# Modulated transformer block: rotary attention, output projection and squared-ReLU feed-forward

A Trainium2 kernel in Tile, and a series of changes to it. Each change is traced through the code, then its result is given.

A `Stream` keeps one queue `S.q` of 128 × 2048 tiles, loaded by the sync engine into five `raw` slots, with three more early on. Entries without a `use` are weights, split into F32R high and low halves that `S.main()` hands out by count; the others are modulation chunks whose `step` runs matmuls into PSUM or a VectorE reduce. After attention and the output projection, the 16 passes of `W1A` multiply the `w1a` tiles by `h2`, whose groups come from `ff_input` after `ff_columns` has formed scale and shift. Each row product of `m_ff` is copied by `out` into the single slot of `mrow` and transposed later by `columns`. Tile orders the engines; slots and PSUM banks go to the tiles of a tag in code order.

## The inputs

The reference program's inputs, by name, type and shape:

~~~text
x: float32 [1, 256, 2048]
c: float32 [1, 2048]
positions: int32 [1, 256]
attn_w_qkv: float32 [1, 2048, 3072]
attn_b_qkv: float32 [1, 3072]
attn_sink: float32 [1, 32]
attn_w_o: float32 [1, 2048, 2048]
attn_b_o: float32 [1, 2048]
mlstm_w_in: float32 [0, 2048, 6160]
mlstm_b_in: float32 [0, 6160]
mlstm_norm_w: float32 [0, 2048]
mlstm_w_o: float32 [0, 2048, 2048]
mlstm_b_o: float32 [0, 2048]
mod_w: float32 [1, 2048, 12288]
mod_b: float32 [1, 12288]
mlp_w1: float32 [1, 2048, 8192]
mlp_b1: float32 [1, 8192]
mlp_w2: float32 [1, 8192, 2048]
mlp_b2: float32 [1, 2048]
ln_mix_g: float32 [1, 2048]
ln_mix_b: float32 [1, 2048]
ln_mlp_g: float32 [1, 2048]
ln_mlp_b: float32 [1, 2048]
~~~

## The kernel

This version passes the check below. Parts that the changes do not touch are left out, as marked.

~~~python
import math
from contextlib import ExitStack
import numpy as np
import concourse.bass as bass
import concourse.tile as tile
from concourse import mybir
from concourse._compat import with_exitstack
from concourse.masks import make_identity
F32 = mybir.dt.float32
F32R = mybir.dt.float32r
I32 = mybir.dt.int32
AF = mybir.ActivationFunctionType
OP = mybir.AluOpType
AX = mybir.AxisListType
PSUM = bass.MemoryType.PSUM
D = 2048
S = 256
NT = S // 128
NK = D // 128
QKV = 3072
FF = 8192
DH = 64
NH = 32
ALPHA = 2.0 ** 0.25
LN_EPS = 1e-5
NEG = -1.0e30
BLK = 4
PRE = 2
OUT_AT = 5
X_AT = 11
SLOT_FILL = (1, 1, 1, 1, 1, 1, 1, 2, 2, 2, 2, 2, 2, 2, 2, 2, 2, 2, 2, 2, 1, 0, 0)
MIXG = (1,) * 16
MIXP = tuple(int(k < 4 or k % 2) for k in range(16))
FFG = (4, 4, 4, 4)
FFP = (2, 2, 4, 0)
GMP = 1
CORD = [4, 0, 5, 1, 2, 3]
UNITS = [(k, p) for k in range(NK) for p in range(3)]
RAWS = 5
MORE = 3
NHIGH = 5
NLOW = 5
VECS = 2
def mod_chunks():
    out = []
    for which, sizes, prods in (("m", MIXG, MIXP), ("f", FFG, FFP)):
        k0 = 0
        for nk, p in zip(sizes, prods):
            out += [("w" + which, p, k0, i) for i in range(2 * p)]
            out += [("c" + which, n, k, 0) for k in range(k0 + p, k0 + nk) for n in range(2)]
            k0 += nk
    for which, p in (("m", GMP), ("f", 0)):
        out += [("rg" + which, h, i, 0) for h in range(p) for i in range(8)]
        out += [("cg" + which, 0, k, 0) for k in range(8 * p, NK)]
    return {c: i for i, c in enumerate(out)}
MODS = mod_chunks()
SEQ = [(0, [1, 2]), (1, [3]), (2, []), ((0, 3), [4]), ((0, 4), [5]), (3, [6]), (4, [7]), (5, []),
       ((1, 3), [8]), ((1, 4), [9]), (6, [10]), (7, [11]), (8, [12]), ((2, 3), [13]),
       (9, [14]), (10, [15]), (11, [])]
XK = {0: 2, 2: 2, 4: 4, 8: 4, 12: 4}
def first_loads():
    out = [("m", 0, 0), ("m", 0, 1)]
    for n, ks in SEQ:
        out.append(("w", n))
        out += [("m", k, i) for k in ks for i in range(2)]
    return out
def first_order():
    cost = dict(gP=1.1, gD=2.37, r=.27, c=.3, a=.16, H=.55, T=.42, S=.42, h=1.0, l=1.18, u=1.37, e=.6, sp=.85, cp=.6)
    ops = {}
    def op(key, eng, after, rank, kind=None):
        ops[key] = eng, cost[kind or key[0]], after, rank
# ... lines 72 to 87 left out
    for n, _ in SEQ:
        q = type(n) is tuple
        for x in range(2):
            h, l = ("h", n, x), ("l", n, x)
            op(h, "ACT", [("w", n)] + [("h",) + v for v in halves[-1:]], 1)
            op(l, "DVE", [h] + [("l",) + v for v in halves[-1:]], 1)
            if len(halves) >= NHIGH:
                ops[h][2].append(freed[len(halves) - NHIGH])
            if len(halves) >= NLOW:
                ops[l][2].append(freed[len(halves) - NLOW])
            halves.append((n, x))
            freed.append(("u", n, 2 + x if q else 2 * x + 1))
# ... lines 100 to 116 left out
    while ops:
        while len(land) < len(loads) and slots:
            v = loads[len(land)]
            d = 2.47 * (1 + XK.get(v[1], 0) / 4 * (v[0] == "m" and v[2] == 0 and v[1] > 0))
            at = max(at, slots.pop(0) + 2.6) + d
# ... lines 122 to 139 left out
        done[key] = eng, t + d
        out.append((t, len(out), key))
        if key in frees:
            slots.append(t + d)
    return [key for _, _, key in sorted(out)]
ORDER_ONLY = mybir.DependencyInfo(mybir.DependencyClass.NoSync, mybir.DependencyReason.DATA)
@with_exitstack
def hybrid_kernel(ctx: ExitStack, tc: tile.TileContext, a, out: bass.AP):
    nc = tc.nc
    cst = ctx.enter_context(tc.tile_pool(name="cst", bufs=1))
    sml = ctx.enter_context(tc.tile_pool(name="sml", bufs=4))
    raws = ctx.enter_context(tc.tile_pool(name="raws", bufs=RAWS))
    whp = ctx.enter_context(tc.tile_pool(name="whp", bufs=NHIGH))
    wlp = ctx.enter_context(tc.tile_pool(name="wlp", bufs=NLOW))
    gen = ctx.enter_context(tc.tile_pool(name="gen", bufs=20))
    psum = ctx.enter_context(tc.tile_pool(name="psum", bufs=8, space=PSUM))
    def bank(name="pa"):
        return psum.tile([128, 512], F32, name=name, tag="bank")
    dram = ctx.enter_context(tc.tile_pool(name="dram", bufs=1, space=bass.MemoryType.DRAM))
    early = ExitStack()
    ctx.push(early.__exit__)
    raws2 = early.enter_context(tc.tile_pool(name="raws2", bufs=MORE))
    more = []
    def g4b(dt=F32):
        if not more:
            early.close()
            more.append(ctx.enter_context(tc.tile_pool(name="gen2", bufs=2 * MORE)))
        return more[0].tile([128, 1024], dt, tag="g4b", name="g4b")
    def g4(dt=F32):
        return gen.tile([128, 1024], dt, tag="g4", name="g4")
    def f32(x):
        return x.bitcast(F32)
    cT = cst.tile([128, NK], F32, name="cT")
    nc.sync.dma_start(cT, a["cT"])
    pack = cst.tile([128, 274], F32, name="pack")
# ... lines 175 to 179 left out
    ident = cst.tile([128, 128], F32, name="ident")
# ... lines 181 to 184 left out
    eps = cst.tile([128, 1], F32, name="eps")
    nc.vector.memset(eps, LN_EPS)
    both = cst.tile([128, 2], F32, name="both")
# ... lines 188 to 191 left out
    nsnk = cst.tile([128, NH], F32, name="nsnk")
    nc.vector.tensor_scalar_mul(nsnk, snk, -1.0)
    cact = cst.tile([128, NK], F32, name="cact")
# ... lines 195 to 197 left out
    def masks():
        msk = cst.tile([128, NT, NT * 128], F32, name="msk")
        nc.gpsimd.memset(msk, 0.0)
        nc.gpsimd.affine_select(out=msk[:, 0, 128:], in_=msk[:, 0, 128:], compare_op=OP.is_ge, fill=NEG, base=0,
                                pattern=[[-1, 128]], channel_multiplier=1)
        nc.gpsimd.affine_select(out=msk[:, 1, :128], in_=msk[:, 1, :128], compare_op=OP.is_ge, fill=NEG, base=0,
                                pattern=[[1, 128]], channel_multiplier=-1)
        return msk
    trig = cst.tile([128, 2, 3, NT, 32], F32, name="trig")
    def rotary_tables():
        tmp = g4()
        posf = cst.tile([128, NT], F32, name="posf")
# ... lines 210 to 245 left out
        def split():
            nc.vector.tensor_copy(hl, raw[:, :512])
            nc.vector.tensor_sub(hl[32:32 + m], raw[32:32 + m, :512], f32(hl[32:32 + m]))
            nc.scalar.copy(sel, one)
        def add(ps, c):
            nc.tensor.matmul(ps, sel[:, c * 128:c * 128 + 128], hl, start=False, stop=True)
        return split, add
    def bias_all(src, b):
        for h in range(2):
            nc.gpsimd.dma_start(b[h], src[:, h * 1024:h * 1024 + 1024].partition_broadcast(128))
        return lambda c: b[c // 2][:, (c % 2) * 512:(c % 2) * 512 + 512]
    cb = cst.tile([128, D], F32, name="cb")
    class Stream:
        def __init__(self):
# ... lines 260 to 270 left out
            self.side = {}
        def plan(self, src, use=None, kept=0):
            self.q.append((src, use, kept))
        def loads(self):
            while len(self.raw) < len(self.q) and self.free:
                if len(self.raw) in self.side:
                    self.side.pop(len(self.raw))()
                self.home.append(self.free.pop(0))
                r = self.home[-1].tile([128, 2048], F32, name="raw")
                nc.sync.dma_start(r, self.q[len(self.raw)][0])
                self.raw.append(r)
        def freed(self, n):
            if self.deep or self.home[n] is raws:
                self.free.append(self.home[n])
        def pinned(self, i):
            if self.pin:
                tc.keep_in_program_order(i)
        def low(self):
            n = len(self.ls)
            r, kept = self.src[n]
            l = (g4, g4b)[kept - 1](F32R) if kept else wlp.tile([128, 1024], F32R, name="wl")
            self.pinned(nc.vector.tensor_sub(l, r, f32(self.hs[n])))
            self.ls.append(l)
            if n % 2:
                self.freed(self.of[n])
        def pump(self, vecs, must=0):
            while len(self.ls) < must or self.at < len(self.q):
                self.loads()
                n = len(self.hs)
                if len(self.ls) < n - 1 and len(self.ls) - self.used < self.nl or len(self.ls) < min(must, n):
                    self.low()
                    continue
                if self.at >= len(self.q) or self.at == self.stop:
                    return
                assert self.at < len(self.raw)
                src, use, kept = self.q[self.at]
                if use is not None:
# ... lines 308 to 316 left out
                h = (g4, g4b)[kept - 1](F32R) if kept else whp.tile([128, 1024], F32R, name="wh")
# ... lines 318 to 323 left out
        def half(self, at):
            n = len(self.hs)
            h = whp.tile([128, 1024], F32R, name="wh")
            s = self.raw[at][:, n % 2 * 1024:n % 2 * 1024 + 1024]
            self.pinned(nc.scalar.copy(h, s))
            self.hs.append(h)
            self.src.append((s, 0))
            self.of.append(at)
        def take(self, at):
            self.q[at][1](self.raw[at])
            self.freed(at)
        def passed(self, loads, chunks):
            self.at, self.im, self.used = loads, chunks, 2 * chunks
        def main(self):
            i = self.im
            self.pump(self.pace, 2 * i + 2)
            self.im += 1
            return self.halves(i)
        def halves(self, i):
            h, l = self.hs[2 * i:2 * i + 2], self.ls[2 * i:2 * i + 2]
            def at(x):
                return lambda k, n=512: x[k * n // 1024][:, k * n % 1024:k * n % 1024 + n]
            return at(h), at(l)
        def done(self, go=True):
            self.used += 1
            if go:
                self.pump(self.pace)
        def vecs(self, n):
            for _ in range(n):
                self.loads()
                if self.q[self.at][1] is None:
                    break
                self.q[self.at][1](self.raw[self.at])
                self.at += 1
                self.freed(self.at - 1)
            self.loads()
    S = Stream()
    class Mod:
        def __init__(self, chunks, width):
            self.chunks = chunks
            self.pairs = width == 64
            self.w = 128 if self.pairs else width
            self.kc = 2048 // (4 * width)
            self.n = len(chunks)
            self.i = 0
            self.first = True
            self.at = None
        def plan(self, i):
            S.plan(a["mod"][self.chunks[i]], self.step)
        def quad(self, lhsT, rhs, stop):
            w = self.w
            for j in range(4):
                i = nc.tensor.matmul(self.ps[32 * j:32 * j + 32, :w], lhsT[j] if type(lhsT) is list else lhsT,
                                     rhs[j], start=self.first, stop=stop)
                if j == 0:
                    S.pinned(i)
                    if S.behind and S.prev is not None:
                        tc.add_manual_dep(i.ins, S.prev.name, ORDER_ONLY, reason="behind")
            self.first = False
# ... lines 383 to 400 left out
        def out(self):
            self.r = sml.tile([128, 256], F32, name="mrow", bufs=1)
            S.pinned(nc.scalar.copy(self.r[:, :self.w], self.ps[:, :self.w]))
    class Col:
        def __init__(self, chunk, dst):
            self.chunk, self.dst = chunk, dst
        def plan(self, i):
            S.plan(a["mod"][self.chunk], self.step)
        def step(self, raw):
            S.pinned(nc.vector.tensor_tensor_reduce(out=raw, in0=raw, in1=cb, scale=1.0, scalar=0.0,
                                                    op0=OP.mult, op1=OP.add, accum_out=self.dst))
    class Group:
        def __init__(self, which, k0, nk, p, mb, dst):
            self.k0, self.nk, self.p, self.mb, self.dst = k0, nk, p, mb, dst
            self.m = Mod([MODS["w" + which, p, k0, i] for i in range(2 * p)], 64 * p) if p else None
            rows = [(self.m, i) for i in range(2 * p)]
            cols = [(Col(MODS["c" + which, n, k, 0], dst[:, n, k:k + 1]), 0)
                    for k in range(k0 + p, k0 + nk) for n in range(2)]
            self.set(rows, cols)
        def set(self, rows, cols):
            self.todo = []
            while rows or cols:
                if rows:
                    self.todo.append(rows.pop(0))
                if cols:
                    self.todo.append(cols.pop(0))
            self.n, self.planned = len(self.todo), 0
        def plan(self, n=1):
            for _ in range(n):
                if self.planned < self.n:
                    m, i = self.todo[self.planned]
                    m.plan(i)
                    self.planned += 1
        def columns(self):
# ... lines 435 to 442 left out
            if self.m.pairs:
                nc.tensor.matmul(pt[:, :2], r[:, :128], both, start=True, stop=True)
                v = pt[:, :2].rearrange("p (n k) -> p n k", n=2)
            elif p == 2:
                nc.tensor.transpose(pt[:, :128], r[:, :128], ident)
                v = pt[:, :128].rearrange("p (n k q) -> p n k q", n=2, k=2)[:, :, :, 0]
            else:
                for h in range(2):
                    nc.tensor.transpose(pt[:, h * 128:h * 128 + 128], r[:, h * 128:h * 128 + 128], ident)
                v = pt[:, :256].rearrange("p (h j q) -> p j h q", h=2, j=4)[:, :, :, 0]
                for n in range(2):
                    d, b = (u[:, n, k0:k0 + 4].rearrange("p (j h) -> p j h", j=2) for u in (self.dst, self.mb))
                    nc.vector.tensor_tensor(d, v[:, 2 * n:2 * n + 2], b, op=OP.add)
                return
            nc.vector.tensor_tensor(self.dst[:, :, k0:k0 + p], v, self.mb[:, :, k0:k0 + p], op=OP.add)
        def turned(self):
            self.pt = self.m.ps[:, 128:130]
            S.pinned(nc.tensor.matmul(self.pt, self.m.r[:, :128], both, start=True, stop=True))
        def added(self):
            k = slice(self.k0, self.k0 + 1)
            d, b = self.dst[:, :, k], self.mb[:, :, k]
            v = self.pt.rearrange("p (n k) -> p n k", n=2) if self.p else d
            S.pinned(nc.vector.tensor_tensor(d, v, b, op=OP.add))
    class Gate(Group):
        def __init__(self, which, p, gb):
            self.row = dram.tile([1, D], F32, name="row" + which)
            rows, cols, self.p, self.gb = [], [], p, gb
            self.ms = []
            for h in range(p):
                m = Mod([MODS["rg" + which, h, i, 0] for i in range(8)], 256)
                m.out = lambda m=m, h=h: self.rows(m, h)
                self.ms.append(m)
                rows += [(m, i) for i in range(8)]
            self.col = cst.tile([128, NK], F32, name="col" + which)
            cols = [(Col(MODS["cg" + which, 0, k, 0], self.col[:, k:k + 1]), 0)
                    for k in range(8 * p, NK)]
            self.set(rows, cols)
        def rows(self, m, h):
            pt = bank("pt")
            r = sml.tile([128, 256], F32, name="mrow", bufs=1)
            nc.scalar.copy(r, m.ps[:, :256])
            for x in range(2):
                nc.tensor.transpose(pt[:, x * 128:x * 128 + 128], r[:, x * 128:x * 128 + 128], ident)
            v = pt[:, :256].rearrange("p (x j q) -> p j x q", x=2, j=4)[:, :, :, 0]
            d = self.col[:, 8 * h:8 * h + 8].rearrange("p (j x) -> p j x", j=4)
            b = self.gb[:, 8 * h:8 * h + 8].rearrange("p (j x) -> p j x", j=4)
            nc.vector.tensor_tensor(d, v, b, op=OP.add)
        def spread(self, g):
            d, b = self.col[:, 8 * self.p:], self.gb[:, 8 * self.p:]
            nc.vector.tensor_tensor(d, d, b, op=OP.add)
            pt = bank("pt")
            nc.tensor.matmul(pt[:NK, :128], self.col, ident, start=True, stop=True)
            r = sml.tile([NK, 128], F32, name="grow", bufs=1)
            nc.scalar.copy(r, pt[:NK, :128])
            nc.gpsimd.dma_start(self.row.rearrange("o (k n) -> (o k) n", k=NK), r)
            for h in range(2):
                nc.gpsimd.dma_start(g[h], self.row[:, h * 1024:h * 1024 + 1024].partition_broadcast(128))
            return lambda c: g[c // 2][:, (c % 2) * 512:(c % 2) * 512 + 512]
    def groups(which, sizes, prods, mb, dst):
        out, k0 = [], 0
        for nk, p in zip(sizes, prods):
            out.append(Group(which, k0, nk, p, mb, dst))
            k0 += nk
        return out
    modm = cst.tile([128, 2, NK], F32, name="modm")
    modf = cst.tile([128, 2, NK], F32, name="modf")
    m_mix = groups("m", MIXG, MIXP, modmb, modm)
    m_ff = groups("f", FFG, FFP, modfb, modf)
    m_gm = Gate("m", GMP, gateb[:, 0])
    m_gf = Gate("f", 0, gateb[:, 1])
    LATE = [(3, 3), (2, 4), (3, 4)] + [(g, 5) for g in range(4)]
    wq = lambda g, p: S.plan(a["wqkv"][12 + (p - 3) * 4 + g])
    FIRST = first_loads()
    for v in FIRST:
        if v[0] == "m":
            if v[1] in XK and v[1] and v[2] == 0:
                S.side[len(S.q)] = lambda k=v[1]: load_x(k)
            m_mix[v[1]].plan()
        elif type(v[1]) is tuple:
            wq(*v[1])
        else:
            S.plan(a["wqkv"][v[1]])
    late = [m_gm, m_ff[0], m_ff[1], m_ff[2]]
    lp = [0]
    def plan_late(n):
        for _ in range(n):
            while lp[0] < len(late) and late[lp[0]].planned == late[lp[0]].n:
                lp[0] += 1
            if lp[0] < len(late):
                late[lp[0]].plan()
    OUTS = [(c, j) for j in range(4) for c in range(4)]
    for n in range(-PRE, OUT_AT + 16):
        plan_late(SLOT_FILL[n + PRE])
        if n == X_AT:
            S.side[len(S.q)] = lambda: load_rows()
        if n + PRE < len(LATE):
            wq(*LATE[n + PRE])
        elif n >= OUT_AT:
            S.plan(a["wo"][OUTS[n - OUT_AT]])
    S.stop = len(S.q)
    W1_FILL = [1, 1, 1, 0, 1, 1, 1, 3, 0, 0, 0, 0, 0, 0, 0, 0]
    W1A = [(kg, fq) for p in ((0, 1), (2, 3)) for q in ((0, 1), (2, 3)) for kg in p for fq in q]
    S.plan(a["w1a"][W1A[0]])
    plan_late(4)
    for n, (kg, fq) in enumerate(W1A):
        left = [m.n - m.planned for m in m_ff]
        for _ in range(max(W1_FILL[n], left[2] if n == 6 else 0, left[2] + left[3] if n == 8 else 0)):
            m_ff[2 if m_ff[2].planned < m_ff[2].n else 3].plan()
        if n:
            S.plan(a["w1a"][kg, fq])
    NF = FF // 128 // BLK
    for blk in range(BLK):
        for f in range(NF):
            if blk:
                if blk == 1 and f % 2:
                    if f == 1:
                        first_gf = len(S.q)
                    m_gf.plan()
                S.plan(a["w1b"][(blk - 1) * NF + f])
        for c in range(4):
            for kg in range(4):
                if blk == 1 and kg % 2:
                    m_gf.plan()
                S.plan(a["w2"][blk, c, kg], None, max(kg - 1, 0) if blk == BLK - 1 and c == 3 else 0)
    acc, xts, held, xs = {}, {}, {}, []
    def part(tiles, t, c):
        return tiles[c][:, t * 512:t * 512 + 512]
    def mm3(ps, xh, xl, wh, wl, start, stop):
        S.pinned(nc.tensor.matmul(ps, xh, wh, start=start, stop=False))
        nc.tensor.matmul(ps, xh, wl, start=False, stop=False)
        S.prev = nc.tensor.matmul(ps, xl, wh, start=False, stop=stop).ins
    def load_x(k0):
        nk = XK[k0]
        xt = g4()
        (nc.sync if k0 else nc.scalar).dma_start(xt[:, :nk * 256].rearrange("p (k t) -> p k t", k=nk),
                                                 a["xT"][:, k0:k0 + nk])
        for k in range(nk):
            xts[k0 + k] = xt[:, k * 256:k * 256 + 256]
    def load_rows():
        for c in range(4):
            xs.append(g4())
            nc.sync.dma_start(xs[c].rearrange("p (t n) -> p t n", t=NT), a["x"][:, :, c * 512:c * 512 + 512])
    def part_of(k, x):
        if k // 4 not in held:
            held[k // 4] = g4(F32R), g4(F32R)
        return held[k // 4][x][:, k % 4 * 256:k % 4 * 256 + 256]
    def modulated(x, k):
        sc, sh = modm[:, 0, k:k + 1], modm[:, 1, k:k + 1]
        if x == "H":
            S.pinned(nc.scalar.activation(part_of(k, 0), xts[k], AF.Identity, scale=sc, bias=sh))
        elif x == "T":
            full[k] = sml.tile([128, 512], F32, name="xm", tag="t2", bufs=3)[:, :256]
            S.pinned(nc.vector.tensor_scalar(full[k], xts[k], sc, sh, op0=OP.mult, op1=OP.add))
        else:
            S.pinned(nc.vector.tensor_sub(part_of(k, 1), full.pop(k), f32(part_of(k, 0))))
            xts.pop(k)
    full = {}
    half = {}
    def evict(c, pss):
        new = c not in acc
        if new:
            acc[c] = (g4b if late_tiles else g4)()
        for t in range(NT):
            bq(pss[t], c)
            add_part(pss[t], t, c, new)
    def banks():
        return [bank() for _ in range(NT)]
    sums = [banks() for _ in range(3)]
    gv = bank("gv")
    for k, m in enumerate(m_mix):
        if m.m is not None:
            m.m.at = lambda k=k: gv[:, k // 2 % 2 * 256:k // 2 % 2 * 256 + 256]
    def unit(wh, wl, n, i):
        k, p = UNITS[4 * n + i]
        hh, hl = held[k // 4]
        for t in range(NT):
            s = slice(k % 4 * 256 + t * 128, k % 4 * 256 + t * 128 + 128)
            mm3(sums[p][t], hh[:, s], hl[:, s], wh(i), wl(i), k == 0, False)
        if k == NK - 1:
            evict(CORD[p], sums[p])
    quarter_of = {}
    def quarter(wh, wl, g, p, i):
        hh, hl = held[g]
        t = i // 2
        if i % 2 == 0:
            quarter_of[g, p, t] = bank()
        for k in (i % 2 * 2, i % 2 * 2 + 1):
            s = slice(k * 256 + t * 128, k * 256 + t * 128 + 128)
            mm3(quarter_of[g, p, t], hh[:, s], hl[:, s], wh(k), wl(k), k == 0, k == 3)
    def spread(c):
        if c == 0:
            spread_to.append(bank())
        ps = spread_to[0]
        for k in range(4):
            kt = 4 * c + k
            i = nc.tensor.matmul(ps[:, k * 128:k * 128 + 128], cact[:, kt:kt + 1].to_broadcast([128, 128]), ident,
                                 start=True, stop=True)
            if k == 0:
                S.pinned(i)
    spread_to = []
    late_tiles = []
    def add_part(ps, t, c, new):
        d = acc[c][:, t * 512:t * 512 + 512]
        if new:
            S.pinned(nc.scalar.copy(d, ps))
        else:
            S.pinned(nc.vector.tensor_add(d, d, ps))
    BEGIN = [(3, 3), (2, 4), (0, 5)]
    def qkv(g, p):
        hh, hl = held[g]
# ... lines 653 to 667 left out
    def run(gen, mid=()):
        next(gen)
        for f in mid:
            f()
        for _ in gen:
            pass
    def idle(n):
        ps = bank()
        for _ in range(n):
            tc.keep_in_program_order(nc.tensor.matmul(
                ps, onesr, onesr[:, None, :].to_broadcast([128, 4, 128]), start=True, stop=True))
# ... lines 679 to 688 left out
    for op, *v in first_order():
# ... lines 690 to 726 left out
        S.loads()
    S.passed(len(FIRST), len(SEQ))
    S.pin = S.deep = False
    S.pace = VECS
    def rope(c, which):
        A, B = acc[c], (g4b if late_tiles else g4)()
        Av = A.rearrange("p (t h d) -> p t h d", t=NT, h=8)
        Bv = B.rearrange("p (t h d) -> p t h d", t=NT, h=8)
        def tab(n):
            return trig[:, which, n, :, None, :].to_broadcast([128, NT, 8, 32])
# ... lines 737 to 745 left out
    def whole(gen):
        for A in gen:
            pass
        return A
    def heads_T(A):
        out = g4()
        for pr in range(2):
            pt = bank("pt")
            for i in range(2):
                for t in range(NT):
                    c = t * 512 + (pr * 2 + i) * 128
                    nc.tensor.transpose(pt[:, i * 256 + t * 128:i * 256 + t * 128 + 128], A[:, c:c + 128], ident)
            nc.scalar.copy(out[:, pr * 512:pr * 512 + 512], pt)
        return out
    qA, qT, PS, PP, PT, oT, ys = {}, {}, {}, {}, {}, {}, {}
    def scores(n):
# ... lines 762 to 770 left out
        P = g4()
        nm = sml.tile([128, 4], F32, name="nm")
# ... lines 773 to 779 left out
        es = sml.tile([128, 4], F32, name="es")
        nc.vector.tensor_add(es, nm, snk[:, hs])
        sm = sml.tile([128, 4], F32, name="sm")
# ... lines 783 to 789 left out
    def normalise(n):
        P, sm, es = PS.pop(n)
        rs = sml.tile([128, 4], F32, name="rs")
        nc.vector.tensor_add(rs, sm, es)
        if n == 15:
            warm = sml.tile([128, 4], F32, name="warm")
            nc.scalar.activation(warm, rs, AF.Sqrt)
        nc.vector.reciprocal(rs, rs)
        for r in range(4):
            v = P[:, r * 256:r * 256 + 256]
            nc.scalar.activation(v, v, AF.Copy, scale=rs[:, r:r + 1])
        PP[n] = P
    def probs_T(n):
        P = PP.pop(n)
        pT = g4()
        for kt in range(NT):
            pt = bank("pt")
            for r in range(4):
                nc.tensor.transpose(pt[:, r * 128:r * 128 + 128],
                                    P[:, r * 256 + kt * 128:r * 256 + kt * 128 + 128], ident)
            nc.scalar.copy(pT[:, kt * 512:kt * 512 + 512], pt)
        PT[n] = pT
# ... lines 812 to 826 left out
    def add_gated(ps, t, c, gt, stats):
        tmp = sml.tile([128, 512], F32, name="tmp", tag="t2", bufs=3)
        z = part(xs, t, c)
        nc.vector.tensor_tensor(tmp, ps, gt(c), op=OP.mult)
        nc.vector.tensor_add(z, z, tmp)
        nc.vector.bn_stats(stats[t][:, c], z)
    def norm_scalars(st):
        mv = sml.tile([128, 2], F32, name="mv")
        nc.vector.bn_aggr(mv, st)
        ve = sml.tile([128, 1], F32, name="ve")
        nc.vector.tensor_scalar_add(ve, mv[:, 1:2], LN_EPS)
        sd = sml.tile([128, 1], F32, name="sd")
        nc.scalar.activation(sd, ve, AF.Sqrt)
        r0 = sml.tile([128, 1], F32, name="r0")
        nc.vector.reciprocal(r0, sd)
        q = sml.tile([128, 1], F32, name="qq")
# ... lines 843 to 847 left out
    def normed(c, t):
        mv, rstd = sc[t]
        z = part(xs, t, c)
        if t and c == 0:
            nm = sml.tile([128, 1], F32, name="nmr")
            nc.vector.scalar_tensor_tensor(nm, mv[:, 0:1], -1.0, rstd, op0=OP.mult, op1=OP.mult)
            sc.append(nm)
        if t:
            tc.keep_in_program_order(nc.scalar.activation(z, z, AF.Identity, scale=rstd, bias=sc[2]))
        else:
            tc.keep_in_program_order(nc.vector.tensor_scalar(z, z, mv[:, 0:1], rstd, op0=OP.subtract, op1=OP.mult))
# ... lines 859 to 863 left out
        def step(t, rs):
            for r in rs:
                s = slice(t * 512 + r * 128, t * 512 + r * 128 + 128)
                mm3(pss[t], oh[:, s], ol[:, s], wh(r), wl(r), r == 0, r == 3)
# ... lines 868 to 901 left out
    def project_0(c):
        for t in range(NT):
            y, z = part(ys, t, c), part(xs, t, c)
            nc.vector.tensor_mul(y, y, g1(c))
            nc.vector.scalar_tensor_tensor(z, z, ALPHA, y, op0=OP.mult, op1=OP.add)
    a2 = cst.tile([128, NK], F32, name="a2")
    b2 = cst.tile([128, NK], F32, name="b2")
    def ff_columns(g):
        m_ff[g].columns()
        s = slice(4 * g, 4 * g + 4)
        scf, shf = modf[:, 0], modf[:, 1]
        nc.vector.tensor_mul(a2[:, s], lnT[:, 0, s], scf[:, s])
        nc.vector.tensor_mul(b2[:, s], lnT[:, 1, s], scf[:, s])
        nc.vector.tensor_add(b2[:, s], b2[:, s], shf[:, s])
# ... lines 916 to 921 left out
    kT = kT[0]
    qT[0] = heads_T(qA[0])
    def mids(n):
        out = []
        if 0 < n <= 16:
            out.append(lambda: probs_T(n - 1))
        if n < 16:
            out.append(lambda: normalise(n))
        return out
    todo = []
    S.behind = True
    for n in range(OUT_AT + 16):
        j, i = n // 4, n % 4
        if n < 16:
            scores(n)
        for f in todo:
            f()
        todo = []
        if n == 3:
            assert all(h is raws for h in S.home[S.at:]), "an early buffer is still in use"
            late_tiles.append(1)
        w = iter(())
        if n + PRE < len(LATE):
            w = qkv(*LATE[n + PRE])
        elif n >= OUT_AT:
            if n == OUT_AT:
                bo = bias_all(a["bo"], [g4b(), g4b()])
            w = project(*OUTS[n - OUT_AT])
        mid = mids(n)
        if j < 3:
            if i == 2:
                turn = rope(j + 1, 1)
                mid += [lambda: next(turn), lambda: next(turn)]
            if i == 3:
                mid.append(lambda: qA.__setitem__(j + 1, next(turn)))
                mid.append(lambda: qT.__setitem__(j + 1, heads_T(qA[j + 1])))
        next(w, None)
        for f in mid:
            f()
        next(w, None)
        if 0 < n <= 16 and n % 2 == 0:
            todo.append(values(n - 1))
        if n == 11:
            g1 = m_gm.spread([g4(), g4()])
            st = [sml.tile([128, 4, 6], F32, name=f"st{t}", bufs=2) for t in range(NT)]
        if n == 17:
            ff_columns(0)
    def ff_input(g):
        both, hf = [g4(F32R), g4(F32R)], g4()
        for kp in range(2):
            pt = bank("pt")
            for i in range(2):
                k = 4 * g + 2 * kp + i
                for t in range(NT):
                    nc.tensor.transpose(pt[:, i * 256 + t * 128:i * 256 + t * 128 + 128],
                                        part(xs, t, k // 4)[:, (k % 4) * 128:(k % 4) * 128 + 128], ident)
            for i in range(2):
                k = 4 * g + 2 * kp + i
                s = slice((2 * kp + i) * 256, (2 * kp + i) * 256 + 256)
                hh, hl = (both[kp][:, i * 512 + x * 256:i * 512 + x * 256 + 256] for x in range(2))
                nc.scalar.activation(hh, pt[:, i * 256:i * 256 + 256], AF.Identity,
                                     scale=a2[:, k:k + 1], bias=b2[:, k:k + 1])
                if i:
                    nc.scalar.activation(hf[:, s], pt[:, i * 256:i * 256 + 256], AF.Identity,
                                         scale=a2[:, k:k + 1], bias=b2[:, k:k + 1])
                else:
                    nc.vector.tensor_scalar(hf[:, s], pt[:, i * 256:i * 256 + 256], a2[:, k:k + 1],
                                            b2[:, k:k + 1], op0=OP.mult, op1=OP.add)
                nc.vector.tensor_sub(hl, hf[:, s], f32(hh))
        return both
    def ff_in(k):
        return h2[k // 4][k % 4 // 2][:, k % 2 * 512:k % 2 * 512 + 512]
    h2 = [ff_input(0)]
    for c in range(1, 4):
        for t in range(NT):
            normed(c, t)
    def square_split(ps, ft, n, u, at):
        rl = sml.tile([128, 512], F32, name="rl", tag="t2", bufs=3)
        e = n * 256
        for i in range(n):
            s = slice(i * 256, i * 256 + 256)
            nc.scalar.activation(rl[:, s], ps[:, s], AF.Relu, bias=b1[:, ft + i:ft + i + 1])
        uf = sml.tile([128, 512], F32, name="uf", tag="t2", bufs=3)
        nc.vector.tensor_mul(uf[:, :e], rl[:, :e], rl[:, :e])
        nc.scalar.copy(u[:, at:at + e], uf[:, :e])
        nc.vector.tensor_sub(u[:, 512 + at:512 + at + e], uf[:, :e], f32(u[:, at:at + e]))
    def square_halves(ps, ft, u, at):
        v = sml.tile([128, 512], F32, name="rl", tag="t2", bufs=3)
        nc.scalar.activation(v[:, 256:], ps[:, 256:], AF.Identity, bias=b1[:, ft:ft + 1])
        nc.vector.tensor_add(v[:, :256], v[:, 256:], ps[:, :256])
        uf = sml.tile([128, 512], F32, name="uf", tag="t2", bufs=3)[:, :256]
        nc.vector.scalar_tensor_tensor(uf, v[:, :256], 0.0, v[:, :256], op0=OP.max, op1=OP.mult)
        h, l = u[:, at:at + 256], u[:, 512 + at:512 + at + 256]
        nc.scalar.copy(h, uf)
        nc.vector.tensor_sub(l, uf, f32(h))
    g2 = None
    uacc = [g4() for _ in range(4)]
    us = []
    opened = {}
    for n, (kg, fq) in enumerate(W1A):
        if n in (1, 4, 9):
            ff_columns((1, 4, 9).index(n) + 1)
        if n in (1, 6, 9):
            h2.append(ff_input(len(h2)))
        wh, wl = S.main()
        for fp in range(2):
            if kg % 2 == 0:
                opened[fq, fp] = bank()
            ps = opened[fq, fp]
            for fi in range(2):
                o = ps[:, fi * 256:fi * 256 + 256]
                for k in range(4):
                    w = (fp * 2 + fi) * 4 + k
                    hb = ff_in(4 * kg + k)
                    hh, hl = hb[:, :256], hb[:, 256:]
                    new, end = kg % 2 == 0 and fi + k == 0, kg % 2 == 1 and fi == 1 and k == 3
                    nc.tensor.matmul(o, wh(w, 128), hh, start=new, stop=False)
                    nc.tensor.matmul(o, wh(w, 128), hl, start=False, stop=False)
                    nc.tensor.matmul(o, wl(w, 128), hh, start=False, stop=end)
            S.done()
            av = uacc[fq][:, fp * 512:fp * 512 + 512]
            if kg == 1:
                nc.scalar.copy(av, ps)
            elif kg == 3:
                nc.vector.tensor_add(av, av, ps)
                u = g4(F32R)
                square_split(av, fq * 4 + fp * 2, 2, u, 0)
                us.append(u)
    def ff_hidden(blk):
        nonlocal g2
        us = []
        for f in range(NF):
            ft = blk * NF + f
            if f % 2 == 0:
                us.append(g4(F32R))
            wh, wl = S.main()
            ps = bank()
            for k in range(NK):
                hb = ff_in(k)
                nc.tensor.matmul(ps, wh(k, 128), hb, start=k == 0, stop=False)
                nc.tensor.matmul(ps[:, :256], wl(k, 128), hb[:, :256], start=False, stop=k == NK - 1)
                if k % 8 == 7:
                    S.done()
            square_halves(ps, ft, us[-1], (f % 2) * 256)
            if blk == 2 and f == 1:
                g2 = m_gf.spread([g4b(), g4b()])
        return us
    def ff_mm(ps, us, kg, t, w, start, stop, ks=range(4)):
        wh, wl = w
        for k in ks:
            n = 4 * kg + k
            s = slice((n % 2) * 256 + t * 128, (n % 2) * 256 + t * 128 + 128)
            u = us[n // 2]
            mm3(ps, u[:, :512][:, s], u[:, 512:][:, s], wh(k), wl(k), start and k == 0, stop and k == 3)
    def ff_out(blk, us, c):
        pss = [bank() for _ in range(NT)]
        for kg in range(4):
            w = S.main()
            for k2 in (0, 2):
                for t in range(NT):
                    ff_mm(pss[t], us, kg, t, w, kg == 0, kg == 3, (k2, k2 + 1))
                S.done()
        return pss
    ys = [g4b() for _ in range(4)]
    bf = bias_all(a["b2"], [g4b(), g4b()])
    S.stop = first_gf
    for blk in range(BLK - 1):
        if blk:
            us = ff_hidden(blk)
        for c in range(4):
            if blk == 1:
                gb = [sml.tile([128, 512], F32, name="gb", tag="t2", bufs=3) for _ in range(2)]
                for n in range(2):
                    nc.gpsimd.dma_start(gb[n], a["lnrow"][n:n + 1, c * 512:c * 512 + 512].partition_broadcast(128))
            for t, ps in enumerate(ff_out(blk, us, c)):
                if blk == 0:
                    nc.vector.tensor_add(part(ys, t, c), ps, bf(c))
                else:
                    nc.vector.tensor_add(part(ys, t, c), part(ys, t, c), ps)
            if blk == 1:
                for t in range(NT):
                    z = part(xs, t, c)
                    nc.vector.scalar_tensor_tensor(z, z, ALPHA, gb[0], op0=OP.mult, op1=OP.mult)
                    nc.vector.scalar_tensor_tensor(z, gb[1], ALPHA, z, op0=OP.mult, op1=OP.add)
        S.stop = 0
    blk = BLK - 1
    us = ff_hidden(blk)
    gb = [[g4(), g4()], [g4(), g4()]]
    for n in range(2):
        for h in range(2):
            nc.gpsimd.dma_start(gb[n][h], a["lnrow"][2 + n:3 + n, h * 1024:h * 1024 + 1024].partition_broadcast(128))
    st = [sml.tile([128, 4, 6], F32, name=f"st{t}", bufs=2) for t in range(NT)]
    def base(c):
        for t in range(NT):
            y, z = part(ys, t, c), part(xs, t, c)
            nc.vector.tensor_mul(y, y, g2(c))
            nc.vector.tensor_add(z, z, y)
    base(0)
    for c in range(3):
        pss = ff_out(blk, us, c)
        base(c + 1)
        for t, ps in enumerate(pss):
            add_gated(ps, t, c, g2, st)
    ws = [S.main() for _ in range(4)]
    for t in range(NT):
        ps = bank()
        for kg in range(4):
            ff_mm(ps, us, kg, t, ws[kg], kg == 0, kg == 3)
        add_gated(ps, t, 3, g2, st)
        mv, rstd = norm_scalars(st[t])
# ... lines 1132 to 1142 left out
def _layout(i):
# ... lines 1144 to 1185 left out
    wa = w1[:, :n0].reshape(4, 4, 128, 4, 4, 128)
    o["w1a"] = cc(wa.transpose(0, 3, 2, 4, 1, 5).reshape(4, 4, 128, 2048))
    wb = w1[:, n0:].reshape(NK, 128, (FF - n0) // 128, 128)
    o["w1b"] = cc(wb.transpose(2, 1, 0, 3).reshape((FF - n0) // 128, 128, 2048))
# ... lines 1190 to 1201 left out
def kernel(**inputs):
# ... lines 1203 to 1206 left out
    for name, v in _layout(inputs).items():
        arrays[f"in_{name}"] = v
        aps[name] = nc.dram_tensor(f"in_{name}", v.shape, mybir.dt.from_np(v.dtype), kind="ExternalInput").ap()
    out = nc.dram_tensor("out_0", (S, D), F32, kind="ExternalOutput").ap()
# ... lines 1211 to 1215 left out
~~~

## The check

Each version is built for the chip and then run in the instruction-level simulator with its race detector on. The run must end, and the outputs must be finite and agree with the reference within bounds. A version can fail by a data race (a PSUM bank conflict among them), a semaphore race, a deadlock, NaN or inf, wrong values, a read of memory that it has not written, or a refusal by the build. The simulator fills memory that was never written with NaN and refuses most reads of bytes that still belong to an earlier tile. Tile gives a tile its slot at its first write; tiles of one tag take their slots in the order in which the code first writes them, while other ready work may be reordered; a deadlock over slots is found when the kernel is built.

## Change 1, to the kernel above

~~~diff
--- before.py
+++ after.py
@@ -548,8 +548,7 @@
         left = [m.n - m.planned for m in m_ff]
         for _ in range(max(W1_FILL[n], left[2] if n == 6 else 0, left[2] + left[3] if n == 8 else 0)):
             m_ff[2 if m_ff[2].planned < m_ff[2].n else 3].plan()
-        if n:
-            S.plan(a["w1a"][kg, fq])
+        S.plan(a["w1a"][kg, fq])
     NF = FF // 128 // BLK
     for blk in range(BLK):
         for f in range(NF):
@@ -1019,9 +1018,8 @@
     us = []
     opened = {}
     for n, (kg, fq) in enumerate(W1A):
-        if n in (1, 4, 9):
-            ff_columns((1, 4, 9).index(n) + 1)
-        if n in (1, 6, 9):
+        if n in (1, 7, 9):
+            ff_columns(len(h2))
             h2.append(ff_input(len(h2)))
         wh, wl = S.main()
         for fp in range(2):
~~~

The change makes the `W1A` loop plan a `w1a` tile on every pass, leaves the earlier `S.plan(a["w1a"][W1A[0]])` in place, and pairs `ff_columns` with `ff_input` at passes 1, 7 and 9. Two things are to be checked: whether the halves `S.main()` returns on each pass belong to that pass's `(kg, fq)`, and whether every `m_ff[3]` step has been issued before `ff_columns(3)` reads its columns.

`S.plan(a["w1a"][W1A[0]])` queues the tile of pass 0, and the loop, now without `if n:`, queues `W1A[0]` again at `n = 0`. `S.q` then holds 17 `w1a` entries for 16 passes. `main` picks by count alone, `return self.halves(i)` after `self.im += 1`. Pass 0 takes the first copy, pass 1 the second, and pass n takes `W1A[n - 1]`.

`W1A[1]` is `(0, 1)`, yet pass 1 sums the weights of `(0, 0)` into `opened[1, fp]`. Pass 2, for `(1, 0)`, multiplies `h2[1]` by the weights of `(0, 1)`. Each later `w1b` and `w2` tile also comes one call late. All have the same shape, so nothing refuses them.

`m_ff[3]` has eight column chunks: one planned at each of n = 2, 4, 5, 6, three at 7, one at 8. Pass 8's `main` now forces the queue only through `W1A[7]`, so the eighth is left to the pumping beyond that. The first place already decides: every hidden sum past pass 0 uses wrong weights, and the output is wrong.

Verdict: it gives wrong values.

Result: the version gave wrong values.

~~~text
output 0 (1, 256, 2048): relative error 1.155e+00 (under 2e-2 is asked for); farthest at (0, 206, 71): -44.844940185546875 for 31.141733169555664
~~~

## Change 2, to the kernel above

~~~diff
--- before.py
+++ after.py
@@ -540,16 +540,14 @@
         elif n >= OUT_AT:
             S.plan(a["wo"][OUTS[n - OUT_AT]])
     S.stop = len(S.q)
-    W1_FILL = [1, 1, 1, 0, 1, 1, 1, 3, 0, 0, 0, 0, 0, 0, 0, 0]
+    plan_late(4)
+    W1_FILL = [1, 1, 0, 1, 0, 2, 1, 3, 0, 0, 0, 0, 0, 0, 0, 0]
     W1A = [(kg, fq) for p in ((0, 1), (2, 3)) for q in ((0, 1), (2, 3)) for kg in p for fq in q]
-    S.plan(a["w1a"][W1A[0]])
-    plan_late(4)
     for n, (kg, fq) in enumerate(W1A):
         left = [m.n - m.planned for m in m_ff]
         for _ in range(max(W1_FILL[n], left[2] if n == 6 else 0, left[2] + left[3] if n == 8 else 0)):
             m_ff[2 if m_ff[2].planned < m_ff[2].n else 3].plan()
-        if n:
-            S.plan(a["w1a"][kg, fq])
+        S.plan(a["w1a"][kg, fq])
     NF = FF // 128 // BLK
     for blk in range(BLK):
         for f in range(NF):
~~~

The change plans the four late modulation chunks ahead of the first `w1a` tile, moves that tile's plan into the loop, and redistributes `W1_FILL`. Two things are to be checked: whether `S.q` still holds each `w1a` tile once in `W1A` order when pumping resumes at `S.stop`, and whether all `m_ff[2]` and `m_ff[3]` steps are issued before `ff_columns` reads them at passes 4 and 9.

`S.stop = len(S.q)` is taken before `plan_late(4)`, so the stop index is unchanged and now names a modulation chunk. The separate plan of `W1A[0]` is gone and the loop plans all 16 tiles, each once, in order. Only entries whose `use` is None give halves, so the chunks in front do not shift the count in `self.halves(i)`. Pass n receives `W1A[n]`.

`SLOT_FILL` sums to 34; `m_gm`, `m_ff[0]` and `m_ff[1]` take 32, so `m_ff[2]` has 2, then 6 after `plan_late(4)`, and 8 after n = 0 and n = 1. `pump` works the queue from the front, so pass 1's `main` has issued all eight before pass 4. `m_ff[3]` gets 1 at n = 3, 2 at 5, 1 at 6, 3 at 7, and the last through `left[2] + left[3]` at 8. Pass 8's `main` issues them before pass 9.

The eighth `m_ff[2]` row, which ends in the `mrow` copy, is queued behind `W1A[0]`. Pass 0 therefore has its halves, and `ff_columns(1)` can read the old row and free the slot.

Verdict: it passes the check.

Result: the version passed the check.

## Change 3, on top of change 2

~~~diff
--- before.py
+++ after.py
@@ -541,7 +541,7 @@
             S.plan(a["wo"][OUTS[n - OUT_AT]])
     S.stop = len(S.q)
     plan_late(4)
-    W1_FILL = [1, 1, 0, 1, 0, 2, 1, 3, 0, 0, 0, 0, 0, 0, 0, 0]
+    W1_FILL = [1, 1, 1, 0, 0, 2, 0, 3, 0, 0, 0, 0, 0, 0, 0, 0]
     W1A = [(kg, fq) for p in ((0, 1), (2, 3)) for q in ((0, 1), (2, 3)) for kg in p for fq in q]
     for n, (kg, fq) in enumerate(W1A):
         left = [m.n - m.planned for m in m_ff]
@@ -1019,7 +1019,7 @@
     for n, (kg, fq) in enumerate(W1A):
         if n in (1, 4, 9):
             ff_columns((1, 4, 9).index(n) + 1)
-        if n in (1, 6, 9):
+        if n in (1, 5, 9):
             h2.append(ff_input(len(h2)))
         wh, wl = S.main()
         for fp in range(2):
~~~

The change redistributes `W1_FILL` and builds the third `ff_input` group at pass 5 instead of pass 6. Two things are to be checked: whether the `g4` slots and PSUM banks that `ff_input(2)` takes at pass 5 can be released by work already written, and whether the `m_ff[3]` chunks left to the pass-8 top-up are all issued before `ff_columns(3)` at pass 9.

At pass 5 the `gen` pool has 20 slots of tag `g4`. `xs` holds 4, `h2` holds two groups of 2, and `uacc` holds 2, since only passes 2 and 3 have written it. `ff_input(2)` adds two tiles of `both` and one `hf`: 4 + 4 + 2 + 3 = 13. Passes 0 and 1 opened four banks, and `nc.scalar.copy(av, ps)` in passes 2 and 3 empties them. Pass 4 opened two more, and `ff_input(2)` takes two `pt`. With all four old banks still uncopied that is eight, and nine with the bank of `ff_columns(2)`, but the copies and the adds that free these five are already written. The columns it reads come from `ff_columns(2)` at pass 4, and `h2[2]` is first used at pass 8.

`m_ff[2]` has 6 chunks planned before the loop and reaches 8 at n = 1. `m_ff[3]` then gets 1 at n = 2, 2 at n = 5 and 3 at n = 7, which makes 6. At n = 8 `left[2] + left[3]` is 2, and both are planned ahead of `W1A[8]`. `main` at pass 8 must work through them to reach its halves, so all eight are issued before `ff_columns(3)` at pass 9.

Verdict: it passes the check.

Result: the version passed the check.

## Change 4, on top of change 3

~~~diff
--- before.py
+++ after.py
@@ -1017,8 +1017,8 @@
     us = []
     opened = {}
     for n, (kg, fq) in enumerate(W1A):
-        if n in (1, 4, 9):
-            ff_columns((1, 4, 9).index(n) + 1)
+        if n in (1, 3, 9):
+            ff_columns((1, 3, 9).index(n) + 1)
         if n in (1, 5, 9):
             h2.append(ff_input(len(h2)))
         wh, wl = S.main()
~~~

The change calls `ff_columns(2)` at pass 3 instead of pass 4 and leaves the `ff_input` calls and the load order alone. Two things are to be checked: whether every `m_ff[2]` step has been issued by the start of pass 3, and whether the bank `ff_columns(2)` needs can be obtained while `opened` still holds banks of unfinished sums.

`m_ff[2]` has eight rows. Two are planned through `SLOT_FILL`, four by `plan_late(4)`, and one each at n = 0 and n = 1, so the eighth stands just ahead of `W1A[1]`. `main` asks for `2 * i + 2` low halves, and `pump` takes entries from the front, so pass 1 cannot get its halves before that row's step has run. By the start of pass 3 all eight are issued. The copy into `mrow` needs the slot of `m_ff[1]`'s row, which `ff_columns(1)` reads at pass 1. That read's bank follows pass 0's in tag order, and `W1A[0]` is queued ahead of the eighth row, so the slot comes free.

`W1A` begins `(0, 0)`, `(0, 1)`, `(1, 0)`, `(1, 1)`. Passes 0 and 1 open four banks. Pass 2 has `kg == 1` and copies the two of `fq` 0 into `uacc[0]`. At pass 3 two sums remain open, those of `fq` 1. Pass 2's matmuls need the whole of `h2[1]`, so the `pt` banks of pass 1 have been read by then. With `m_ff[2]`'s own sum and the two being copied, five of eight banks are in use at most here, so the transposes of `ff_columns(2)` get theirs without pass 3's copies.

Verdict: it passes the check.

Result: the version passed the check.

## Change 5, on top of change 3

~~~diff
--- before.py
+++ after.py
@@ -541,7 +541,7 @@
             S.plan(a["wo"][OUTS[n - OUT_AT]])
     S.stop = len(S.q)
     plan_late(4)
-    W1_FILL = [1, 1, 1, 0, 0, 2, 0, 3, 0, 0, 0, 0, 0, 0, 0, 0]
+    W1_FILL = [2, 2, 1, 1, 1, 2, 1, 0, 0, 0, 0, 0, 0, 0, 0, 0]
     W1A = [(kg, fq) for p in ((0, 1), (2, 3)) for q in ((0, 1), (2, 3)) for kg in p for fq in q]
     for n, (kg, fq) in enumerate(W1A):
         left = [m.n - m.planned for m in m_ff]
@@ -1017,9 +1017,9 @@
     us = []
     opened = {}
     for n, (kg, fq) in enumerate(W1A):
-        if n in (1, 4, 9):
-            ff_columns((1, 4, 9).index(n) + 1)
-        if n in (1, 5, 9):
+        if n in (1, 3, 8):
+            ff_columns((1, 3, 8).index(n) + 1)
+        if n in (1, 5, 8):
             h2.append(ff_input(len(h2)))
         wh, wl = S.main()
         for fp in range(2):
~~~

The change moves modulation chunks earlier through `W1_FILL`, calls `ff_columns(2)` at pass 3, and calls `ff_columns(3)` and `ff_input(3)` at pass 8. Two things are to be checked: whether all `m_ff[2]` and `m_ff[3]` chunks are planned and issued before the `ff_columns` calls that read them, and whether the `g4` slots `ff_input(3)` takes at pass 8 are available beside `xs`, `h2` and `uacc`.

`m_ff[2]` has 6 chunks before the loop and `W1_FILL[0]` is 2, so all eight precede `W1A[0]`. `m_ff[3]` gets 2, 1, 1, 1, 2, 1 at n = 1 to 6, eight in all. Both are issued ahead of passes 3 and 8. At pass 8 `xs`, `h2` and `uacc` hold 4 + 6 + 4 of the `g4` slots; `ff_input(3)` adds 3, making 17 of 20.

What decides is `mrow`, with `bufs=1`. The eighth row's `out` copies into it on ScalarE, while `m_ff[1]`'s row holds the slot until `ff_columns(1)` transposes it at pass 1. That transpose needs a bank, which follows `opened[0, 0]` and `opened[0, 1]` in tag order. Those are first written with the high halves of `W1A[0]`, which are ScalarE copies too.

The row's load and step precede the load and split of `W1A[0]`, and `project` pumps both with `S.pin` set, so `keep_in_program_order` keeps `out`'s copy first on ScalarE. The copy waits for the transpose, the transpose for the banks, the banks for the halves, the halves for the copy. VectorE still frees column chunks, until five unsplit `w1a` tiles fill `raws`.

Verdict: it deadlocks.

Result: the version deadlocked.

~~~text
DeadlockException: Deadlock detected!
Tile mrow_3518 (needed by I-3519, InstTensorCopy from kernel.py::403) is waiting for a slot of tag 'mrow' (without tag= or offset=, a tile's tag is its name) of pool 'sml' (bufs=1); all of that tag's slots are held by mrow_2973.
Tile raw_3637 (needed by I-3638, InstDMACopy from kernel.py::280) is waiting for a slot of tag 'raw' (without tag= or offset=, a tile's tag is its name) of pool 'raws' (bufs=5); all of that tag's slots are held by raw_3478, raw_3508, raw_3530, raw_3590, raw_3630.
If the tiles on a line above must be live at the same time, raise bufs= for their tag or give some of them another tag.
  line 1209, in kernel: with tile.TileContext(nc) as tc:
~~~
